# Respacing of the early gate products that fill the tensor engine during attention

A Trainium2 kernel in raw Bass, reviewed for correctness before it was run.

## The reference

~~~python
import math
import jax
import jax.numpy as jnp
from jax import lax
import numpy as np
D_MODEL = 1024
BATCH = 1
SEQ = 128
DEPTH = 2
DEC_BATCH = 1
DEC_SEQ = 512
PAST_LEN = 256
GRID_W = 64
Q_BLOCK = 128
CHUNK = 32
ROPE_THETA = 10000.0
EPS = 1e-6
LB_FLOOR = 1e-30
N_MOD = 6
N_BRANCH = 4
BRANCH_W = D_MODEL // 4
A_HEADS = 4
A_KV_HEADS = 2
A_HEAD_DIM = BRANCH_W // A_HEADS
C_HEADS = 4
C_HEAD_DIM = BRANCH_W // (2 * C_HEADS)
B_HEADS = 4
B_KEY_DIM = BRANCH_W // B_HEADS
B_VAL_DIM = BRANCH_W // B_HEADS
D_HEADS = 4
D_KEY_DIM = BRANCH_W // (2 * D_HEADS)
D_VAL_DIM = BRANCH_W // D_HEADS
D_GATE_RANK = 16
D_GATE_TAU = 16.0
D_FF = 11 * D_MODEL // 4
CONV_WIDTH = 3
IN_SPLITS = (
    A_HEADS * A_HEAD_DIM, A_KV_HEADS * A_HEAD_DIM, A_KV_HEADS * A_HEAD_DIM,
    2 * C_HEADS * C_HEAD_DIM, 2 * C_HEADS * C_HEAD_DIM, 2 * C_HEADS * C_HEAD_DIM,
    B_HEADS * B_KEY_DIM, B_HEADS * B_VAL_DIM, B_HEADS * B_KEY_DIM, B_HEADS * B_KEY_DIM, B_HEADS * B_VAL_DIM,
    D_HEADS * D_KEY_DIM, D_HEADS * D_KEY_DIM, D_HEADS * D_VAL_DIM, D_HEADS * D_VAL_DIM, D_GATE_RANK, D_GATE_RANK,
    N_BRANCH * D_MODEL,
)
IN_WIDTH = sum(IN_SPLITS)
kernel_name = 'hybrid_diffusion_prefix_trunk_step'
def rms_norm(x, g):
    xf = x.astype(jnp.float32)
    y = xf * lax.rsqrt(jnp.mean(xf * xf, axis=-1, keepdims=True) + EPS)
    return (y * g.astype(jnp.float32)).astype(x.dtype)
def axial_rope_tables(n_tokens, head_dim):
    rows = n_tokens // GRID_W
    row = jnp.repeat(jnp.arange(rows), GRID_W).astype(jnp.float32)
    col = jnp.tile(jnp.arange(GRID_W), rows).astype(jnp.float32)
    half = head_dim // 2
    freqs = ROPE_THETA ** (-jnp.arange(0, half, 2, dtype=jnp.float32) / half)
    ang_r = row[:, None] * freqs
    ang_c = col[:, None] * freqs
    ang = jnp.concatenate([ang_r, ang_r, ang_c, ang_c], axis=-1)
    return jnp.cos(ang), jnp.sin(ang)
def apply_rope(x, cos, sin):
    q4 = x.shape[-1] // 4
    xs = x.reshape(x.shape[:-1] + (2, 2, q4))
    rot = jnp.concatenate([-xs[..., 1:2, :], xs[..., 0:1, :]], axis=-2).reshape(x.shape)
    y = x.astype(jnp.float32) * cos[:, None, :] + rot.astype(jnp.float32) * sin[:, None, :]
    return y.astype(x.dtype)
def attend(q, k, v, scale):
    b, tq = q.shape[:2]
    nb = tq // Q_BLOCK
    qb = jnp.moveaxis(q.reshape((b, nb, Q_BLOCK) + q.shape[2:]), 1, 0)
    kf = k.astype(jnp.float32)
    vf = v.astype(jnp.float32)
    def block(qblk):
        s = jnp.einsum('bqgrd,bkgd->bgrqk', qblk.astype(jnp.float32), kf) * scale
        p = jax.nn.softmax(s, axis=-1)
        return jnp.einsum('bgrqk,bkgv->bqgrv', p, vf)
    o = lax.map(block, qb)
    return jnp.moveaxis(o, 0, 1).reshape((b, tq) + o.shape[3:]).astype(q.dtype)
def chunked_gla(q, k, v, log_a, s0):
    bsz, t, h, dk = q.shape
    dv = v.shape[-1]
    n = t // CHUNK
    q, k, log_a = [a.astype(jnp.float32).reshape(bsz, n, CHUNK, h, dk) for a in (q, k, log_a)]
    v = v.astype(jnp.float32).reshape(bsz, n, CHUNK, h, dv)
    cum = jnp.cumsum(log_a, axis=2)
    cum_last = cum[:, :, -1]
    mask = jnp.tril(jnp.ones((CHUNK, CHUNK), dtype=bool))[:, :, None, None]
    diff = cum[:, :, :, None] - cum[:, :, None, :]
    decay = jnp.where(mask, jnp.exp(jnp.where(mask, diff, 0.0)), 0.0)
    scores = jnp.einsum('bnthk,bnshk,bntshk->bnhts', q, k, decay)
    o_intra = jnp.einsum('bnhts,bnshv->bnthv', scores, v)
    q_in = q * jnp.exp(cum)
    k_out = k * jnp.exp(cum_last[:, :, None] - cum)
    def step(s, xs):
        qi, ko, vc, cl = xs
        o = jnp.einsum('bthk,bhkv->bthv', qi, s)
        s = jnp.exp(cl)[..., None] * s + jnp.einsum('bthk,bthv->bhkv', ko, vc)
        return s, o
    xs = tuple(jnp.moveaxis(a, 1, 0) for a in (q_in, k_out, v, cum_last))
    s_final, o_inter = lax.scan(step, s0.astype(jnp.float32), xs)
    o = o_intra + jnp.moveaxis(o_inter, 0, 1)
    return o.reshape(bsz, t, h, dv), s_final
def bidir_gla(q, k_f, k_b, v, la_f, la_b, s0_f, s0_b):
    o_f, s_f = chunked_gla(q, k_f, v, la_f, s0_f)
    flip = lambda a: jnp.flip(a, axis=1)
    o_b, s_b = chunked_gla(flip(q), flip(k_b), flip(v), flip(la_b), s0_b)
    return o_f + flip(o_b), s_f, s_b
def hgrn_forget(z, lb):
    z = z.astype(jnp.float32)
    log_f = jnp.logaddexp(jnp.log(jnp.maximum(lb, LB_FLOOR)), jnp.log1p(-lb) + jax.nn.log_sigmoid(z))
    k = (1.0 - lb) * jax.nn.sigmoid(-z)
    return k, log_f
def conv_ffn(h, w_up, conv_w, conv_b, w_down):
    u = h @ w_up
    pad = CONV_WIDTH // 2
    t = u.shape[1]
    up = jnp.pad(u, ((0, 0), (pad, pad), (0, 0)))
    u = sum(up[:, j:j + t] * conv_w[j] for j in range(CONV_WIDTH)) + conv_b
    a, g = jnp.split(u, 2, axis=-1)
    return (jax.nn.silu(g) * a) @ w_down
def trunk_layer(x, cond, ctx, p, lam_init):
    bsz, t, _ = x.shape
    dt = x.dtype
    mod = jax.nn.silu(cond) @ p['w_ada'] + p['b_ada']
    sh1, sc1, g1, sh2, sc2, g2 = [m[:, None, :] for m in jnp.split(mod, N_MOD, axis=-1)]
    h = rms_norm(x, p['norm1_g']) * (1 + sc1) + sh1
    z = h @ p['w_in']
    (a_q, a_k, a_v, c_q, c_k, c_v, b_q, b_i, b_ff, b_fb, b_g,
     d_q, d_k, d_v, d_g, d_rf, d_rb, merge_logits) = jnp.split(z, np.cumsum(IN_SPLITS)[:-1].tolist(), axis=-1)
    aq = rms_norm(a_q.reshape(bsz, t, A_HEADS, A_HEAD_DIM), p['a_qn_g'])
    ak = rms_norm(a_k.reshape(bsz, t, A_KV_HEADS, A_HEAD_DIM), p['a_kn_g'])
    av = a_v.reshape(bsz, t, A_KV_HEADS, A_HEAD_DIM)
    cq = rms_norm(c_q.reshape(bsz, t, 2 * C_HEADS, C_HEAD_DIM), p['c_qn_g'])
    ck = rms_norm(c_k.reshape(bsz, t, 2 * C_HEADS, C_HEAD_DIM), p['c_kn_g'])
    cv = c_v.reshape(bsz, t, C_HEADS, 2 * C_HEAD_DIM)
    if ctx is None:
        ctx_out = [ak, av, ck.reshape(bsz, t, C_HEADS, 2, C_HEAD_DIM), cv]
        s_hgrn = jnp.zeros((bsz, 2, B_HEADS, B_KEY_DIM, B_VAL_DIM), jnp.float32)
        s_gla = jnp.zeros((bsz, 2, D_HEADS, D_KEY_DIM, D_VAL_DIM), jnp.float32)
    else:
        ctx_ak, ctx_av, ctx_ck, ctx_cv, s_hgrn, s_gla = ctx
        cos_a, sin_a = axial_rope_tables(t, A_HEAD_DIM)
        cos_c, sin_c = axial_rope_tables(t, C_HEAD_DIM)
        aq = apply_rope(aq, cos_a, sin_a)
        ak = jnp.concatenate([ctx_ak, apply_rope(ak, cos_a, sin_a)], axis=1)
        av = jnp.concatenate([ctx_av, av], axis=1)
        cq = apply_rope(cq, cos_c, sin_c)
        ck = jnp.concatenate([ctx_ck.reshape(bsz, -1, 2 * C_HEADS, C_HEAD_DIM), apply_rope(ck, cos_c, sin_c)], axis=1)
        cv = jnp.concatenate([ctx_cv, cv], axis=1)
    y_a = attend(aq.reshape(bsz, t, A_KV_HEADS, A_HEADS // A_KV_HEADS, A_HEAD_DIM), ak, av,
                 A_HEAD_DIM ** -0.5).reshape(bsz, t, BRANCH_W)
    cq = cq.reshape(bsz, t, C_HEADS, 2, C_HEAD_DIM)
    ck = ck.reshape(bsz, -1, C_HEADS, 2, C_HEAD_DIM)
    o1 = attend(cq[:, :, :, 0:1], ck[:, :, :, 0], cv, C_HEAD_DIM ** -0.5)
    o2 = attend(cq[:, :, :, 1:2], ck[:, :, :, 1], cv, C_HEAD_DIM ** -0.5)
    lq1, lk1, lq2, lk2 = p['c_lambda'].astype(jnp.float32)
    lam = jnp.exp(jnp.sum(lq1 * lk1)) - jnp.exp(jnp.sum(lq2 * lk2)) + lam_init
    y_c = (rms_norm((o1 - lam * o2)[:, :, :, 0], p['c_subln_g']) * (1.0 - lam_init)).reshape(bsz, t, BRANCH_W)
    bq = jax.nn.silu(b_q).reshape(bsz, t, B_HEADS, B_KEY_DIM)
    bi = b_i.reshape(bsz, t, B_HEADS, B_VAL_DIM)
    lb = p['b_lb'].reshape(2, B_HEADS, B_KEY_DIM)
    kb_f, lf_f = hgrn_forget(b_ff.reshape(bsz, t, B_HEADS, B_KEY_DIM), lb[0])
    kb_b, lf_b = hgrn_forget(b_fb.reshape(bsz, t, B_HEADS, B_KEY_DIM), lb[1])
    o_b, sb_f, sb_b = bidir_gla(bq, kb_f, kb_b, bi, lf_f, lf_b, s_hgrn[:, 0], s_hgrn[:, 1])
    y_b = (rms_norm(o_b, p['b_norm_g']) * jax.nn.silu(b_g.reshape(bsz, t, B_HEADS, B_VAL_DIM))).reshape(bsz, t, BRANCH_W)
    dq = d_q.reshape(bsz, t, D_HEADS, D_KEY_DIM) * D_KEY_DIM ** -0.5
    dk = d_k.reshape(bsz, t, D_HEADS, D_KEY_DIM)
    dv = d_v.reshape(bsz, t, D_HEADS, D_VAL_DIM)
    la_f, la_b = [(jax.nn.log_sigmoid((r @ p['d_alpha_w'][i] + p['d_alpha_b'][i]).astype(jnp.float32))
                   / D_GATE_TAU).reshape(bsz, t, D_HEADS, D_KEY_DIM) for i, r in enumerate((d_rf, d_rb))]
    o_d, sd_f, sd_b = bidir_gla(dq, dk, dk, dv, la_f, la_b, s_gla[:, 0], s_gla[:, 1])
    y_d = (rms_norm(o_d, p['d_norm_g']) * jax.nn.silu(d_g.reshape(bsz, t, D_HEADS, D_VAL_DIM))).reshape(bsz, t, BRANCH_W)
    branches = jnp.stack([y_a, y_b, y_c, y_d], axis=2).astype(dt)
    proj = jnp.einsum('btnw,nwd->btnd', branches, p['w_branch'])
    gates = jax.nn.sigmoid(merge_logits.reshape(bsz, t, N_BRANCH, D_MODEL))
    mixed = jnp.sum(gates * proj, axis=2) @ p['w_out']
    x = x + g1 * mixed
    h2 = rms_norm(x, p['norm2_g']) * (1 + sc2) + sh2
    x = x + g2 * conv_ffn(h2, p['w_up'], p['conv_w'], p['conv_b'], p['w_down'])
    if ctx is None:
        ctx_out = ctx_out + [jnp.stack([sb_f, sb_b], axis=1), jnp.stack([sd_f, sd_b], axis=1)]
        return x, ctx_out
    return x, None
def setup_inputs(seed: int = 0) -> dict:
    key = jax.random.key(seed)
    ks = iter(jax.random.split(key, 40))
    def nrm(shape, scale):
        return jax.random.normal(next(ks), shape, jnp.float32) * scale
    def gain(shape):
        return 1.0 + nrm(shape, 0.02)
    return {
        'x_prompt': nrm((BATCH, SEQ, D_MODEL), 1.0),
        'x_sample': nrm((DEC_BATCH, DEC_SEQ, D_MODEL), 1.0),
        'cache_a_k': nrm((DEC_BATCH, DEPTH, PAST_LEN, A_KV_HEADS, A_HEAD_DIM), 1.0),
        'cache_a_v': nrm((DEC_BATCH, DEPTH, PAST_LEN, A_KV_HEADS, A_HEAD_DIM), 1.0),
        'cache_c_k': nrm((DEC_BATCH, DEPTH, PAST_LEN, C_HEADS, 2, C_HEAD_DIM), 1.0),
        'cache_c_v': nrm((DEC_BATCH, DEPTH, PAST_LEN, C_HEADS, 2 * C_HEAD_DIM), 1.0),
        'state_hgrn': nrm((DEC_BATCH, DEPTH, 2, B_HEADS, B_KEY_DIM, B_VAL_DIM), 0.5),
        'state_gla': nrm((DEC_BATCH, DEPTH, 2, D_HEADS, D_KEY_DIM, D_VAL_DIM), 0.5),
        'c': nrm((DEC_BATCH, D_MODEL), 1.0),
        'c_ctx': nrm((D_MODEL,), 1.0),
        'w_ada': nrm((DEPTH, D_MODEL, N_MOD * D_MODEL), 0.5 * D_MODEL ** -0.5),
        'b_ada': nrm((DEPTH, N_MOD * D_MODEL), 0.02),
        'norm1_g': gain((DEPTH, D_MODEL)),
        'norm2_g': gain((DEPTH, D_MODEL)),
        'w_in': nrm((DEPTH, D_MODEL, IN_WIDTH), D_MODEL ** -0.5),
        'a_qn_g': gain((DEPTH, A_HEAD_DIM)),
        'a_kn_g': gain((DEPTH, A_HEAD_DIM)),
        'c_qn_g': gain((DEPTH, C_HEAD_DIM)),
        'c_kn_g': gain((DEPTH, C_HEAD_DIM)),
        'c_lambda': nrm((DEPTH, 4, C_HEAD_DIM), 0.1),
        'c_subln_g': gain((DEPTH, 2 * C_HEAD_DIM)),
        'b_lb_logits': nrm((2, DEPTH, B_HEADS * B_KEY_DIM), 0.5),
        'b_norm_g': gain((DEPTH, B_VAL_DIM)),
        'd_alpha_w': nrm((DEPTH, 2, D_GATE_RANK, D_HEADS * D_KEY_DIM), D_GATE_RANK ** -0.5),
        'd_alpha_b': nrm((DEPTH, 2, D_HEADS * D_KEY_DIM), 0.1),
        'd_norm_g': gain((DEPTH, D_VAL_DIM)),
        'w_branch': nrm((DEPTH, N_BRANCH, BRANCH_W, D_MODEL), BRANCH_W ** -0.5),
        'w_out': nrm((DEPTH, D_MODEL, D_MODEL), D_MODEL ** -0.5),
        'w_up': nrm((DEPTH, D_MODEL, 2 * D_FF), D_MODEL ** -0.5),
        'conv_w': nrm((DEPTH, CONV_WIDTH, 2 * D_FF), CONV_WIDTH ** -0.5),
        'conv_b': nrm((DEPTH, 2 * D_FF), 0.01),
        'w_down': nrm((DEPTH, D_FF, D_MODEL), D_FF ** -0.5),
    }
def reference(x_prompt, x_sample, cache_a_k, cache_a_v, cache_c_k, cache_c_v, state_hgrn, state_gla,
              c, c_ctx, w_ada, b_ada, norm1_g, norm2_g, w_in, a_qn_g, a_kn_g, c_qn_g, c_kn_g,
              c_lambda, c_subln_g, b_lb_logits, b_norm_g, d_alpha_w, d_alpha_b, d_norm_g,
              w_branch, w_out, w_up, conv_w, conv_b, w_down):
    lb_p = jax.nn.softmax(b_lb_logits.astype(jnp.float32), axis=1)
    lb_all = jnp.cumsum(lb_p, axis=1) - lb_p[:, :1]
    y_prompt = x_prompt
    y_sample = x_sample
    collected = [[] for _ in range(6)]
    for l in range(DEPTH):
        p = {
            'w_ada': w_ada[l], 'b_ada': b_ada[l], 'norm1_g': norm1_g[l], 'norm2_g': norm2_g[l],
            'w_in': w_in[l], 'a_qn_g': a_qn_g[l], 'a_kn_g': a_kn_g[l], 'c_qn_g': c_qn_g[l],
            'c_kn_g': c_kn_g[l], 'c_lambda': c_lambda[l], 'c_subln_g': c_subln_g[l],
            'b_lb': lb_all[:, l], 'b_norm_g': b_norm_g[l], 'd_alpha_w': d_alpha_w[l],
            'd_alpha_b': d_alpha_b[l], 'd_norm_g': d_norm_g[l], 'w_branch': w_branch[l],
            'w_out': w_out[l], 'w_up': w_up[l], 'conv_w': conv_w[l], 'conv_b': conv_b[l],
            'w_down': w_down[l],
        }
        lam_init = 0.8 - 0.6 * math.exp(-0.3 * l)
        y_prompt, ctx_l = trunk_layer(y_prompt, c_ctx[None, :], None, p, lam_init)
        cached = (cache_a_k[:, l], cache_a_v[:, l], cache_c_k[:, l], cache_c_v[:, l],
                  state_hgrn[:, l], state_gla[:, l])
        y_sample, _ = trunk_layer(y_sample, c, cached, p, lam_init)
        for acc, arr in zip(collected, ctx_l):
            acc.append(arr)
    new_cache_a_k, new_cache_a_v, new_cache_c_k, new_cache_c_v, new_state_hgrn, new_state_gla = [
        jnp.stack(acc, axis=1) for acc in collected]
    return (y_prompt, y_sample, new_cache_a_k, new_cache_a_v, new_cache_c_k, new_cache_c_v, new_state_hgrn, new_state_gla)
_drawn_inputs = setup_inputs
def setup_inputs(seed=0):
    import zlib
    import numpy as np
    out = dict(_drawn_inputs(seed))
    spreads = {}
    factors = {'cache_a_k': 8.0,
     'cache_a_v': 6.668,
     'state_hgrn': 8.0,
     'state_gla': 8.0,
     'norm2_g': 6.856,
     'a_qn_g': 8.0,
     'a_kn_g': 7.58,
     'c_qn_g': 8.0,
     'c_kn_g': 2.861,
     'c_lambda': 7.05,
     'c_subln_g': 23.079,
     'b_norm_g': 27.113,
     'd_norm_g': 25.029,
     'conv_b': 8.0,
     'cache_c_k': 8.0,
     'cache_c_v': 8.0}
    for name, (base, spread) in spreads.items():
        noise = np.random.default_rng([zlib.crc32(name.encode()), seed]).standard_normal(out[name].shape)
        drawn = base * np.exp(spread * noise) if base else spread * noise
        out[name] = jnp.asarray(drawn.astype(out[name].dtype))
    for name, factor in factors.items():
        out[name] = (out[name] * factor).astype(out[name].dtype)
    return out
~~~

## The kernel before

This version passed the check below.

Parts that the change does not touch are left out, as marked.

~~~python
from contextlib import ExitStack
import concourse.bass as bass
from concourse import mybir
F32 = mybir.dt.float32
F32R = mybir.dt.float32r
U8 = mybir.dt.uint8
ALU = mybir.AluOpType
ACT = mybir.ActivationFunctionType
AX = mybir.AxisListType
P = 128
D = 1024
KT = D // P
DEPTH = 2
TS, TC = 512, 128
T = TS + TC
NT = T // P
PAST = 256
FF = 2816
FT = FF // P
EPS = 1e-6
LB_FLOOR = 1e-30
SEG = ((0, TS), (TS, T))
HALF = T // 2
EDGE = 512
HALVES = ((0, HALF, EDGE - HALF), (HALF, T, EDGE))
Z_COLS = 3360
AQ, BG, CQ, DG, AK, CK, BQ, BFF, BFB, BKF, BKB, DQ, DK, DR, DAB, NZ = 0, 2, 4, 6, 8, 9, 11, 13, 15, 17, 19, 21, 22, 23, 24, 25
DAF = DR
MIXT = 8
V_A, V_C, V_B, V_D, NV = 0, 128, 384, 640, 896
(C_BADA, C_N1, C_N2, C_CB, C_AQ, C_AK, C_CQ, C_CK, C_SUB, C_BN, C_DN, C_AB, C_W0, C_W1, C_W2, C_LB, C_COND, C_LC, C_LAM, NCOL) = (
    0, 48, 56, 64, 108, 109, 110, 111, 112, 113, 114, 115, 117, 161, 205, 249, 257, 273, 276, 404)
N_SLOT = 4
N_ADA1, N_ADA_Z, N_ADA = 8, 20, 24
ADA1 = (0, 4, 1, 5, 2, 6, 3, 7)
SLOT_W = 2048
Z_PLAN = [(0, "q", AQ), (1, "kv", AK), (2, "fm", CQ), (3, "fm", CK), (13, "r", DR), (4, "tm", V_C), (5, "silu", BQ),
          (6, "tm", V_B), (7, "ff", BFF), (8, "ff", BFB), (9, "silu", BG), (10, "dqk", DQ), (11, "tm", V_D), (12, "silu", DG)]
NC_Z = len(Z_PLAN)
QK_AT = 4
# ... lines 41 to 49 left out
Z_TILES, V_TURNS, U_Z = [], [], []
EV_ADA, EV_Z = [], [[] for _ in range(DEPTH)]
CHUNK_ADA, CHUNK_Z = [], [[] for _ in range(DEPTH)]
CHUNK0, EV0 = [], []
ADA_JOBS = [(0, s) for s in ADA1]
ADA_AFTER = [[], []]
def z_order():
    g = u = 0
    for c in range(NC_Z):
        tiles = z_tiles(c)
        Z_TILES.append([])
        V_TURNS.append([])
        for kind, dst, j in tiles:
            Z_TILES[c].append((g, kind, dst, j))
            U_Z.append(u)
            g, u = g + 1, u + 1
        for kind, dst, j in tiles:
            if kind == "v":
                V_TURNS[c].append((g, dst, j))
                U_Z.append(None)
                g = g + 1
    return g, u
G_MIX, U_MIX = z_order()
N_LATE, N_EV_LATE = 6 + 24 + 4 + 4 + 22 + 16, 126
def layer_order():
    chunk = ev = len(ADA_JOBS)
    for a in range(len(ADA_JOBS)):
        CHUNK_ADA.append(a)
        EV_ADA.append(a)
    for l in range(DEPTH):
        jobs = [(l, s) for s in range(N_ADA1, N_ADA_Z)] + ([(l + 1, s) for s in range(N_ADA1)] if l + 1 < DEPTH else [])
        EV_Z[l] = [None] * G_MIX
        for c in range(NC_Z):
            CHUNK_Z[l].append(chunk if l + c else None)
            chunk += 1 if l + c else 0
            ADA_AFTER[l].append([])
            for n, (g, kind, dst, j) in enumerate(Z_TILES[c]):
                EV_Z[l][g] = ev
                ev += 1
                if jobs and (c or n) and (l == 0 or n):
                    ADA_AFTER[l][c].append((n, len(ADA_JOBS)))
                    ADA_JOBS.append(jobs.pop(0))
                    CHUNK_ADA.append(chunk)
                    EV_ADA.append(ev)
                    chunk, ev = chunk + 1, ev + 1
            for g, dst, j in V_TURNS[c]:
                EV_Z[l][g] = ev
                ev += 1
        assert not jobs, jobs
        CHUNK0.append(chunk)
        EV0.append(ev)
        chunk, ev = chunk + N_LATE, ev + N_EV_LATE
layer_order()
ADA_SET = 4
def ada_row(a):
    return 0 if a < N_ADA1 else (a - N_ADA1) % ADA_SET
def ada_turns(a):
    return a + 1 if a < N_ADA1 else N_ADA1 + (a - N_ADA1) // ADA_SET + 1
ADA_DONE = [sum(len(x) for y in ADA_AFTER[:l] for x in y) + len(ADA1) for l in range(DEPTH + 1)]
MERGE = [(it, n) for it in (0, 1, 2, 3, 5, 7, 4, 6) for n in (0, 2)] + [(it, 1) for it in range(KT)]
N_IN, N_EARLY = 24, 6
G_D, EV_D = G_MIX + 2 * N_IN, 2 * N_IN
C_EARLY, C_MIX, C_D, C_OUT, C_UP, C_DOWN = 0, 6, 30, 34, 38, 60
G_OUT, G_UP, G_DOWN = G_D + 10, G_D + 18, G_D + 62
U_IN, U_D, U_OUT, U_UP, U_DOWN, N_UNITS = (U_MIX + u for u in (6, 30, 34, 42, 86, 102))
EV_MIX, EV_OUT, EV_UP, EV_DOWN = 0, 58, 66, 110
USES_Z = [(G_MIX + 1) // 2, G_MIX // 2, 0, 0]
USES_IN = [N_IN, N_IN, 0, 0]
USES = [u + a + n for u, a, n in zip(USES_Z, USES_IN, (18, 18, 17, 17))]
LEAD, LEAD2 = 3, 2
UNITS_AT = []
def unit_order():
    nxt = LEAD
    chunk = [c for c in range(NC_Z) for _ in Z_TILES[c]]
    for c in range(NC_Z):
        for n, (g, kind, _, _) in enumerate(Z_TILES[c]):
            UNITS_AT.append([])
            done = U_Z[g] - (1 if kind == "t4" else 0)
            while nxt < U_MIX and nxt <= done + LEAD and chunk[nxt] <= c + (2 if c + 1 == QK_AT and n == 1 else 1):
                UNITS_AT[-1].append(nxt)
                nxt += 1
    assert nxt == U_MIX
unit_order()
STEPS = 4096
QK_TILES = [(AQ, C_AQ, 64), (AQ + 1, C_AQ, 64), (AK, C_AK, 64), (CQ, C_CQ, 32), (CQ + 1, C_CQ, 32),
            (CK, C_CK, 32), (CK + 1, C_CK, 32)]
NQK = len(QK_TILES)
ATT = [(AQ + j, (0, 64), 64, AK, 0, (V_A, V_A + 64), j) for j in range(2)] + \
      [(CQ + h // 2, (64 * (h % 2), 64 * (h % 2) + 32), 32, CK + h // 2, 1 + h // 2, (V_C + 64 * h,), 2 + h // 2) for h in range(4)]
NS = len(ATT)
GLA = [(BQ, (BKF, BKB), (BFF, BFB), BG, V_B, 64, 1, C_BN), (BQ + 1, (BKF + 1, BKB + 1), (BFF + 1, BFB + 1), BG + 1, V_B + 128, 64, 1, C_BN),
       (DQ, (DK, DK), (DAF, DAB), DG, V_D, 32, 2, C_DN)]
LEVELS = 7
NG = NT * NS
GATE_FILL, FIRST_FILL = ((1, 1), (1, 5), (0, 2), (4, 2)), 8
TURN0 = [8 * (g // NS) + (0, 2, 4, 5, 6, 7)[g % NS] for g in range(NG)] + [8 * NT]
NTURN = 8 * NT
NPASS = LEVELS + 1
NGRP = sum(g[6] for g in GLA)
NSC = NGRP * 2 * NPASS
BLOCKS = [("start", 0)]
FILL = [4]
for _x, _g in enumerate(GLA):
    for _b in range(2 * _g[6] * NPASS):
        BLOCKS.append((_x, _b))
        FILL.append(3 if _g[6] == 1 else (3, 3, 3, 4)[_b % 4])
    for _b, _n in zip(("turn", "states", "outputs", "squares"), ((2, 3, 1, 0), (3, 4, 3, 0), (4, 4, 6, 6))[_x]):
        BLOCKS.append((_x, _b))
        FILL.append(_n)
assert sum(FILL) == 10 * N_IN, sum(FILL)
AT = {b: n for n, b in enumerate(BLOCKS)}
def d_gate(it):
    return 5 * (it - N_EARLY)
def d_branch(j):
    return 1 + j + j // 4
def level_blocks(p):
    n = 64 if p == LEVELS else 32
    return [(slice(b * n, b * n + n), slice(c * n, c * n + n)) for b, c in ((b, b ^ 1 if p >= LEVELS - 1 else b) for b in range(P // n))]
def done_before(n):
    return sum(FILL[:n]) // 10
def halves_before(g):
    return min(2 * N_EARLY, (FIRST_FILL + sum(sum(GATE_FILL[i % 4]) for i in range(g))) // KT)
def keys(i):
    return 1 if i == NT - 1 else (TS + PAST) // P
class Chain:
    def __init__(self, sem):
        self.sem, self.n, self.base = sem, 0, 0
    def layer(self, l):
        self.l, self.n, self.base = l, 0, l * STEPS
    def mark(self, ins):
        self.n += 1
        ins.then_inc(self.sem, 1)
    def settle(self, eng):
        eng.wait_ge(self.sem, self.base + self.n)
    def enter(self, it, per):
        self.n0, self.per, self.base = self.n, per, self.l * STEPS - per + it * per
    def leave(self, count):
        assert self.n - self.n0 == self.per, (self.n - self.n0, self.per)
        self.n, self.base = self.n0 + count * self.per, self.l * STEPS
    def end(self, eng):
        assert self.n <= STEPS, self.n
        if self.n < STEPS:
            eng.sem_inc(self.sem, STEPS - self.n)
def build(nc, A, O):
    ctx = ExitStack()
    with ctx:
        def sb(name, shape, dt=F32):
            return ctx.enter_context(nc.sbuf_tensor(name, shape, dt))
        def both(name, shape):
            with nc.sbuf_tensor(name, shape, F32) as plain:
                pass
            return plain, sb(name + "_split", shape, F32R)
        def sem(name):
            return ctx.enter_context(nc.semaphore(name))
        BIG, BIG_R = both("BIG", [P, KT * T])
        HH, HH_R = both("HH", [P, KT, T])
        HL, HL_R = both("HL", [P, KT, T])
        RING, RING_R = both("RING", [P, N_SLOT, SLOT_W])
        WHI, WHI_R = both("WHI", [P, 4096])
        ZT, ZT_R = both("ZT", [P, NZ, T])
        V, V_R = both("V", [P, NT * NV])
        WORK, WORK_R = both("WORK", [P, 3200])
        CONST, CONST_R = both("CONST", [P, 6 * P])
        MASK = sb("MASK", [P, NPASS, P], U8)
        CACHE, CACHE_R = both("CACHE", [P, 3 * PAST + 2 * V_B])
        KTC = CACHE[:, 0:3 * PAST].rearrange("p (a n) -> p a n", a=3)
        VC = CACHE[:, 3 * PAST:].rearrange("p (t n) -> p t n", t=2)
        FIN = CACHE[:, 0:384].rearrange("p (a b n) -> p a b n", a=2, b=3)
        ST = sb("ST", [P, 2, 3, NT, 64])
        COLS = sb("COLS", [P, NCOL])
        MOD = sb("MOD", [P, 48, 2])
        MODN = sb("MODN", [P, 16, 2])
        A1 = sb("A1", [P, KT, 2])
        A2 = sb("A2", [P, KT, 2])
        SC_AT = 2 * ADA_SET - 2
        SC32 = sb("SC32", [P, KT, 32 + SC_AT])
        SEL = sb("SEL", [P, 2 * ADA_SET])
        LBE = sb("LBE", [P, 2, 2, 2])
        LBM = sb("LBM", [P, 2, 2])
        LBF = sb("LBF", [P, 2, 2])
        OML = sb("OML", [P, 2, 2])
        NLAM = sb("NLAM", [P, 1])
        WAL = sb("WAL", [32, 2, P])
        SUBG = sb("SUBG", [P, 1])
        EPSC = sb("EPSC", [P, 1])
        NMX = sb("NMX", [P, 3, 2])
        SUMS = sb("SUMS", [P, 3, 2])
        RCP = sb("RCP", [P, 3, 2])
        QG = sb("QG", [P, 2])
        DEC = sb("DEC", [P, 2, NT])
        PS = ctx.enter_context(nc.psum_tensor("PS", [P, 4, 1024], F32))
        XD = nc.dram_tensor("x_kept", [P, KT * T], F32).ap()
        LOGITS = nc.dram_tensor("gates_kept", [P, N_EARLY, T], F32).ap()
        IDENT, ONES, BLK64, BLK32, ROTA, ROTC = (CONST[:, i * P:(i + 1) * P] for i in range(6))
        BLK64_R, BLK32_R, ROTA_R, ROTC_R = (CONST_R[:, i * P:(i + 1) * P] for i in range(2, 6))
        BLK64 = BLK64_R.bitcast(F32)
        MASK_IN = ZT[:, 23:25, :].rearrange("p a t -> p (a t)")[:, 0:NPASS * P]
        XT = BIG[:].rearrange("p (k t) -> p k t", k=KT)
        cosA, sinA, cosC, sinC = (BIG[:, i * TS:(i + 1) * TS] for i in range(4))
        TMP = [BIG[:, 2048 + i * T:2048 + (i + 1) * T] for i in range(2)]
        VT = [BIG[:, 3328 + i * T:3328 + (i + 1) * T] for i in range(2)]
        PROB = [[BIG[:, 768 * (2 * b + m):768 * (2 * b + m + 1)] for m in range(2)] for b in range(3)]
        PROBT = [WHI[:, 768 * b:768 * b + 768] for b in range(4)]
        SCORE = BIG[:, 0:2560].rearrange("p (h n t) -> p h n t", h=4, n=NT)
        KM = [BIG[:, 2560:3200], BIG[:, 3200:3840]]
        KOT = BIG[:, 3840:5120].rearrange("p (d i n) -> p d i n", d=2, i=NT)
        SQ = [WORK[:, 0:T], WORK[:, T:2 * T]]
        SQ_HI, SQ_LO = [BIG_R[:, 3328 + i * T:3328 + (i + 1) * T] for i in range(2)], [WORK_R[:, 0:T], WORK_R[:, T:2 * T]]
        ROT_HI, ROT_LO = BIG_R[:, 4608:5120], BIG_R[:, 2048 + T:2048 + T + TS]
        SQ_SUM = WORK[:, 3 * T:4 * T]
        XN = [WORK[:, 0:T], WORK[:, T:2 * T], WORK[:, 3 * T:4 * T]]
        RSTD = [WORK[:, 2 * T:3 * T], WORK[:, 3 * T:4 * T]]
        FB = [[WORK[:, (2 * b + h) * T:(2 * b + h + 1) * T] for h in range(2)] for b in range(2)]
        YSQ, YRSTD = WORK[:, 0:T], WORK[:, T:2 * T]
        KO = WORK[:, 2 * T:4 * T].rearrange("p (d t) -> p d t", d=2)
        ROW = [WORK[:, 2560 + 256 * b:2816 + 256 * b] for b in range(2)]
        LMS = WORK[:, 3152:3154]
        SG = WORK[:, 3136:3152].rearrange("p (a b) -> p a b", a=2)
        LPR = WORK[:, 3072:3136].rearrange("p (a n) -> p a n", a=2)
        QM = [RING[:, b, 1280:1280 + T] for b in range(2)]
        SX = RING[:, 2:4, 1280:1280 + T]
        W_APART = WHI_R[:, 2816:3840]
        W4 = [WHI_R[:, 2048:3072], WHI_R[:, 0:1024], WHI_R[:, 1024:2048]]
        W2 = [WHI_R[:, 1408 * b:1408 * b + 1408] for b in range(2)]
        W_OUT = W2 + [W_APART]
        V_AC = V[:, 0:NT * V_B].rearrange("p (i n) -> p i n", i=NT)
        V_BD = V[:, NT * V_B:].rearrange("p (i n) -> p i n", i=NT)
        M_HI = [V_R[:, T * k:T * (k + 1)] for k in range(7)] + [CACHE_R[:, 384:384 + T]]
        Y_HI = [[V_R[:, 0:T], V_R[:, T:2 * T]], [ZT_R[:, 18, :], ZT_R[:, 19, :]], [V_R[:, 2 * T:3 * T], M_HI[7]], [ZT_R[:, 23, :], ZT_R[:, 24, :]]]
        Y_AT = [0, 4, 2, 6]
        GATE = [WHI[:, 2816 + T * b:2816 + T * (b + 1)] for b in range(2)]
        GATED = WORK[:, 2560:3200]
        D_GATED = [GATED, WORK[:, 0:T]]
        LOGIT = [WORK[:, T * b:T * (b + 1)] for b in (0, 1, 2, 3, 0, 4)]
        GATE_D = [None, None, KM[0], KM[1]] + [WORK[:, T * b:T * (b + 1)] for b in (2, 3)] + GATE
        W_EARLY = WHI_R[:, 3072:4096]
        OUT_G = [[ZT[:, BQ, :]], [ZT[:, BQ + 1, :]], [ZT[:, DQ, :], ZT[:, DK, :]]]
        D_HI = [V_R[:, T * k:T * (k + 1)] for k in range(7)] + [HH_R[:, k, :] for k in range(KT)] + [HL_R[:, k, :] for k in range(7)]
# ... lines 288 to 301 left out
        half_gate, half_kept, gates_in, gate_ready, gate_used = (sem(n) for n in ("half_gate", "half_kept", "gates_in", "gate_ready", "gate_used"))
        gate_sent = [sem(f"gate_sent{n}") for n in range(N_EARLY)]
        pe_done = sem("pe_done")
        gemm_free = [sem(f"gemm_free{i}") for i in range(4)]
# ... lines 306 to 321 left out
        N_PARAM = 16 * 7
        N_STORE = 16 * 2
# ... lines 324 to 327 left out
        ATT_OUT = PS[:, 3, 0:512].rearrange("p (b a t) -> p b a t", b=2, t=P)
        HALF_GATE = PS[:, 3, 512:512 + HALF]
# ... lines 330 to 347 left out
        MS_AT = [2] + [use(g + 6)[0] for g in (G_OUT, G_DOWN, G_OUT)]
        LATE = [ZT[:, t:t + 4, :].rearrange("p a t -> p (a t)")[:, 0:2048] for t in (0, 4, 16, 20)]
        LATE_ROW = [pair(use(G_OUT + 4)[0])[:, 512 * h:512 * h + 256] for h in range(2)]
        LATE_COLUMNS = pair(use(G_OUT + 7)[0])[:, 0:16]
# ... lines 352 to 371 left out
        FIRST, FIRST_R = (z[:, 13:17, :].rearrange("p a t -> p (a t)")[:, 0:SLOT_W].rearrange("p (k n) -> p k n", n=256) for z in (ZT, ZT_R))
# ... lines 373 to 382 left out
        def _(sp):
# ... lines 384 to 392 left out
            for l in range(DEPTH):
                EARLY, MIX, LAST, OUT, UP, DOWN = (CHUNK0[l] + c for c in (C_EARLY, C_MIX, C_D, C_OUT, C_UP, C_DOWN))
# ... lines 395 to 450 left out
                def send_gate(n):
                    sp.wait_ge(half_kept, l * 2 * N_EARLY + 2 * n + 2)
                    sp.dma_start(LOGITS[:, n, :], LOGIT[n]).then_inc(gate_sent[n], 16)
                for n in range(N_EARLY):
                    gate_chunk(EARLY + n, n)
                    if n >= 4:
# ... lines 457 to 462 left out
                sp.wait_ge(ko_turned, l * 6 + 6)
                for n in range(N_EARLY):
                    sp.wait_ge(gate_sent[n], l * 16 + 16)
                    sp.dma_start(gate_d(n), LOGITS[:, n, :]).then_inc(gates_in, 16)
# ... lines 467 to 506 left out
        def _(pe):
# ... lines 508 to 510 left out
            for l in range(DEPTH):
                EARLY, MIX, LAST, OUT, UP, DOWN = (CHUNK0[l] + c for c in (C_EARLY, C_MIX, C_D, C_OUT, C_UP, C_DOWN))
# ... lines 513 to 598 left out
                    pe.wait_ge(rot_lo, l * NQK + (i + 1))
                    turn_by = ROTA_R if hd == 64 else ROTC_R
                    pe.matmul(pair(3)[:, 0:TS], turn_by, ROT_HI, start=True, stop=False)
                    pe.matmul(pair(3)[:, 0:TS], turn_by, ROT_LO, start=False, stop=True).then_inc(qk_rot, 1)
                def decay(d):
                    if d:
                        pe.wait_ge(al_lin, l * 2 + 1)
                    else:
                        pe.wait_ge(qk_rstd, l * NQK + NQK)
                        wait_taken(pe, l, z_index(DR))
                    wide(pair(2), WAL[:, d, :], ZT[0:32, DR, :], True, True).then_inc(al_full, 1)
                def two_products(g, weights, ready, hi=h_hi, lo=h_lo, in_ring=True):
                    for n in range(2):
                        wait_room(pe, l, g + n)
                    for k in range(KT):
                        ready(k)
                        for n, (w_hi, w_lo) in enumerate(weights):
                            ins = block_product(use(g + n)[0], w_hi[:, k, :], w_lo[:, k, :], hi(k), lo(k), k == 0, k == KT - 1, in_ring and k + n == 0)
                            if k == KT - 1:
                                ins.then_inc(pe_done, 1)
                def values(c, g, tiles):
                    u = U_Z[Z_TILES[c][0][0]]
                    for n, i in enumerate(tiles):
                        out, ti = pair(use(g)[0])[:, 256 * n:256 * n + 256], slice(i * P, (i + 1) * P)
                        for k in range(KT):
                            w_hi, w_lo = w_z(u + k // 4, 256)[:, k % 4, :], z_raw(RING_R, l, c, k // 4)[:, k % 4, :]
                            release(pe.matmul(out, h_hi(k)[:, ti], w_hi, start=k == 0, stop=False), i + k == 0)
                            pe.matmul(out, h_lo(k)[:, ti], w_hi, start=False, stop=False)
                            ins = pe.matmul(out, h_hi(k)[:, ti], w_lo, start=False, stop=k == KT - 1)
                    ins.then_inc(pe_done, 1)
                def z_ready(k):
                    among_first(k)
                    pe.wait_ge(h_ready, l * 16 + (k + 1))
                turned = None
                for c in range(NC_Z):
                    if c == QK_AT:
                        pe.wait_ge(params_in, (l + 1) * N_PARAM)
                    for n, (g, kind, dst, j) in enumerate(Z_TILES[c]):
                        lo_ready(U_Z[g])
                        if kind in ("t4", "t1"):
                            wait_room(pe, l, g)
                            lo_ready(U_Z[Z_TILES[c][1][0]])
                            values(c, g, range(4) if kind == "t4" else (4,))
                        elif c:
                            wait_room(pe, l, g)
                            product(use(g)[0], w_z(U_Z[g]), z_raw(RING_R, l, c, j), h_hi, h_lo, KT, n == 0)
                        elif n:
                            two_products(g - 1, [(w_z(i), z_raw(RING_R, l, c, i)) for i in range(2)], z_ready, in_ring=l > 0)
                            if l == 0:
                                pe.wait_ge(mod_ready, 4)
                        for at, a in ADA_AFTER[l][c]:
                            if at == n:
                                if turned is not None:
                                    ada_turn(turned)
                                ada(a, n < len(Z_TILES[c]) - 1)
                                turned = a if ada_row(a) == ADA_SET - 1 else None
                    if 0 <= c - QK_AT - 1 < NQK:
                        head_mean_square(c - QK_AT - 1)
                    if 0 <= c - QK_AT - 2 < NQK:
                        rotate(c - QK_AT - 2)
                    if c == 12:
                        decay(0)
                    for n, (g, dst, j) in enumerate(V_TURNS[c]):
                        of = next(t[0] for t in Z_TILES[c] if t[3] == j)
                        wait_taken(pe, l, of)
                        wait_room(pe, l, g)
                        for i in range(NT):
                            last = pe.transpose(pair(use(g)[0])[:, i * P:(i + 1) * P], VT[j][:, i * P:(i + 1) * P], IDENT)
                        last.then_inc(pe_done, 1)
                decay(1)
                if turned is not None:
                    ada_turn(turned)
                def gate_parts():
                    for n in range(N_EARLY):
                        w_hi, w_lo = tiles_of(W_EARLY), raw(RING_R, EARLY + n, 0, P, P, KT)
                        for h, (a, b, _) in enumerate(HALVES):
                            if h == 0:
                                lo_ready(U_MIX + n)
                            if n + h:
                                pe.wait_ge(half_kept, l * 2 * N_EARLY + 2 * n + h)
                            for k in range(KT):
                                release(pe.matmul(HALF_GATE, w_hi[:, k, :], h_hi(k)[:, a:b], start=k == 0, stop=False), h + k == 0)
                                pe.matmul(HALF_GATE, w_hi[:, k, :], h_lo(k)[:, a:b], start=False, stop=False)
                                ins = pe.matmul(HALF_GATE, w_lo[:, k, :], h_hi(k)[:, a:b], start=False, stop=k == KT - 1)
                                if k == KT - 1:
                                    ins.then_inc(half_gate, 1)
                                yield
                gates = gate_parts()
                def gate_fill(g, n):
                    for _ in range(GATE_FILL[g % 4][n]):
                        next(gates, None)
                pe.wait_ge(mod_ready, (5, 7)[l])
                for _ in range(FIRST_FILL):
                    next(gates)
                pe.wait_ge(al_lin, l * 2 + 2)
                pe.wait_ge(qk_done, l * NQK + NQK)
                wait_taken(pe, l, G_MIX - 1)
                wait_taken(pe, l, G_MIX - 2)
                def scores(g):
                    i, u = divmod(g, NS)
                    q, r0, rows, k, kc = ATT[u][:5]
                    if g:
                        pe.wait_ge(p_ready, l * 2 * NG + 2 * g)
                    r = [slice(a, a + rows) for a in r0]
                    ti = slice(i * P, (i + 1) * P)
                    if i == NT - 1:
                        for m in range(2):
                            pe.matmul(pair(m)[:, 0:P], ZT[r[m], q, ti], ZT[r[m], k, TS:T], start=True, stop=True).then_inc(s_full, 1)
                        return
                    for m in range(2):
                        pe.matmul(pair(m)[:, 0:TS], ZT[r[m], q, ti], ZT[r[m], k, 0:TS], start=True, stop=True)
                    for m in range(2):
                        pe.matmul(pair(m)[:, TS:TS + PAST], ZT[r[m], q, ti], KTC[r[m], kc, :], start=True, stop=True).then_inc(s_full, 1)
                def turn(g, second):
                    if not 0 <= g < NG:
                        return
                    t = TURN0[g] + second
                    if t == TURN0[g + 1]:
                        return
                    pe.wait_ge(normed_p, l * NTURN + (t + 1))
                    if t:
                        pe.wait_ge(pt_kept, l * NTURN + t)
                    for k in range(keys(g // NS)):
                        last = pe.transpose(pair(2)[:, k * P:(k + 1) * P], PROB[g % 3][second][:, k * P:(k + 1) * P], IDENT)
                    last.then_inc(pt_full, 1)
                def weigh(g):
                    if not 0 <= g < NG or g % NS in (2, 4):
                        return
                    i, u = divmod(g, NS)
                    t = TURN0[g + 1] - 2
                    vs = ATT[u][5] if u < 2 else ATT[u - 1][5] + ATT[u][5]
                    pe.wait_ge(pt_kept, l * NTURN + (t + 2))
                    if g and u in (0, 3):
                        pe.wait_ge(o_taken, l * 2 * NT + (2 * i if u == 0 else 2 * i + 1))
                    for k in range(keys(i)):
                        for e, v in enumerate(vs):
                            vals = value(NT - 1, v) if i == NT - 1 else value(k, v) if k < 4 else VC[:, k - 4, v:v + 64]
                            last = pe.matmul(ATT_OUT[64 * e:64 * e + 64, ATT[u][6] // 2, ATT[u][6] % 2, :], vals, PROBT[(t + e) % 4][:, k * P:(k + 1) * P],
                                             start=k == 0, stop=k == keys(i) - 1)
                    last.then_inc(pv_done, 1)
                for g in range(NG + 3):
                    if g < NG:
                        scores(g)
                    turn(g - 2, 1)
                    weigh(g - 3)
                    gate_fill(g, 0)
                    turn(g - 1, 0)
                    gate_fill(g, 1)
                for _ in gates:
                    pass
                pe.wait_ge(half_kept, (l + 1) * 2 * N_EARLY)
                pe.wait_ge(o_taken, l * 2 * NT + 2 * NT)
                def mix_weights(m):
                    return tiles_of(W2[m % 2][:, 0:1280]), raw(RING_R, MIX + m, 0, P, P, 10)
                def merge_parts():
                    for m in range(N_IN):
                        n, g = MERGE[m][1], G_MIX + 2 * m
                        w_hi, w_lo = mix_weights(m)
                        wait_room(pe, l, g)
                        lo_ready(U_IN + m)
                        for k in range(KT):
                            ins = block_product(use(g)[0], w_hi[:, k, :], w_lo[:, k, :], h_hi(k), h_lo(k), k == 0, k == KT - 1, k == 0)
                            if k == KT - 1:
                                ins.then_inc(pe_done, 1)
                            yield
                        wait_room(pe, l, g + 1)
                        if m == 0:
                            pe.wait_ge(crstd_ready, l * 2 + 2)
                        for k in range(2):
                            pe.wait_ge(y_lo, l * 8 + (Y_AT[n] + k + 1))
                            ins = block_product(use(g + 1)[0], w_hi[:, KT + k, :], w_lo[:, KT + k, :], Y_HI[n][k], ZT_R[:, 2 * n + k, :], k == 0, k == 1, False)
                            if k == 1:
                                ins.then_inc(pe_done, 1)
                            yield
                parts = merge_parts()
                def fill(x, b):
                    for _ in range(FILL[AT[x, b]]):
                        next(parts)
                def mean_square_c(j):
# ... lines 778 to 787 left out
                for x, (q, _, a, gate, vb, rows, groups, _) in enumerate(GLA):
                    before = sum(g[6] for g in GLA[:x])
                    for p in range(NPASS):
                        pe.wait_ge(lvl_ready, l * 3 * NPASS + (x * NPASS + p + 1))
# ... lines 792 to 846 left out
                for h in range(2):
                    g = G_D + d_gate(N_EARLY + h)
                    wait_room(pe, l, g)
                    lo_ready(U_D + 2 * h)
# ... lines 851 to 925 left out
        def _(act):
# ... lines 927 to 941 left out
            for l in range(DEPTH):
                EARLY, MIX, LAST, OUT, UP, DOWN = (CHUNK0[l] + c for c in (C_EARLY, C_MIX, C_D, C_OUT, C_UP, C_DOWN))
# ... lines 944 to 1117 left out
                def gates_kept(count):
                    nonlocal halves
                    while halves < count:
                        n, h = divmod(halves, 2)
                        act.wait_ge(half_gate, l * 2 * N_EARLY + halves + 1)
                        if h and n + 1 < N_EARLY:
                            early_unit(n + 1)
                        if n == 4 and h == 0:
# ... lines 1126 to 1128 left out
                def exponentials(g):
                    n = keys(g // NS) * P
                    for m in range(2):
                        act.wait_ge(nmax_ready, l * 2 * NG + (2 * g + m + 1))
                        if g >= 3:
                            act.wait_ge(pt_full, l * NTURN + min(TURN0[g - 3] + m + 1, TURN0[g - 2]))
                        act.activation(PROB[g % 3][m][:, 0:n], pair(m)[:, 0:n], ACT.Exp, bias=NMX[:, g % 3, m:m + 1],
                                       accum_out=SUMS[:, g % 3, m:m + 1]).then_inc(p_ready, 1)
                def keep_turned(g, second):
                    if not 0 <= g < NG:
                        return
                    n, t = keys(g // NS) * P, TURN0[g] + second
                    if t == TURN0[g + 1]:
                        return
# ... lines 1143 to 1146 left out
                act.wait_ge(al_ready, l * 2 + 2)
                for g in range(NG + 3):
                    gates_kept(halves_before(g))
                    keep_turned(g - 2, 1)
                    if g < NG:
                        exponentials(g)
                    keep_turned(g - 1, 0)
                gates_kept(2 * N_EARLY)
                def mix_unit(m):
                    width = 1280 if m < N_IN else 1024
# ... lines 1157 to 1194 left out
                for x, g in enumerate(GLA):
                    before = sum(y[6] for y in GLA[:x])
                    gates_before(AT[x, "turn"])
                    for d in range(2):
# ... lines 1199 to 1246 left out
                def last_gate(it):
                    g = G_D + d_gate(it)
                    act.activation(GATE[it - N_EARLY], acc(use(g)[0]), ACT.Sigmoid).then_inc(gemm_free[use(g)[0]], 1)
                act.wait_ge(gates_in, (l + 1) * 16 * N_EARLY)
                parked(0)
                parked(1)
# ... lines 1253 to 1361 left out
        def _(v):
# ... lines 1363 to 1374 left out
            for l in range(DEPTH):
                EARLY, MIX, LAST, OUT, UP, DOWN = (CHUNK0[l] + c for c in (C_EARLY, C_MIX, C_D, C_OUT, C_UP, C_DOWN))
# ... lines 1377 to 1552 left out
                for d in range(2):
                    v.wait_ge(al_log, l * 2 + (d + 1))
                    nv.scalar_tensor_tensor(out=TMP[d], in0=TMP[d], scalar=0.0, in1=SQ[d], op0=ALU.min, op1=ALU.subtract).then_inc(al_cut, 1)
                def maxima(g):
                    for m in range(2):
                        v.wait_ge(s_full, l * 2 * NG + (2 * g + m + 1))
                        nv.tensor_reduce(NMX[:, g % 3, m:m + 1], pair(m)[:, 0:keys(g // NS) * P], AX.X, ALU.max, negate=True).then_inc(nmax_ready, 1)
                def normalise(g):
                    i, u = divmod(g, NS)
                    p = [PROB[g % 3][m][:, 0:keys(i) * P] for m in range(2)]
                    r = [RCP[:, g % 3, m:m + 1] for m in range(2)]
                    v.wait_ge(p_ready, l * 2 * NG + (2 * g + 2))
                    link(nv.reciprocal(RCP[:, g % 3, :], SUMS[:, g % 3, :]))
                    if u < 2:
# ... lines 1567 to 1576 left out
                early = 1
                for g in range(NG + 1):
                    while early < N_EARLY and 2 * early <= halves_before(g - 1):
                        early_lo(early)
                        early += 1
                    if g % NS == 5:
                        outputs(g // NS, 0)
                    if g > NS and g % NS == 3:
                        outputs(g // NS - 1, 1)
                    if g:
                        normalise(g - 1)
                    if g < NG:
                        maxima(g)
                assert early == N_EARLY
                outputs(NT - 1, 1)
                def norm_c(j):
# ... lines 1593 to 1646 left out
                def normed_outputs(x, grp):
                    _, _, _, gate, _, _, _, gain = GLA[x]
                    g0 = sum(g[6] for g in GLA[:x]) + grp
                    v.wait_ge(go_rstd, l * NGRP + (g0 + 1))
                    link(nv.tensor_tensor(YRSTD, OUT_G[x][grp], YRSTD, ALU.mult))
                    nv.scalar_tensor_tensor(out=ZT[:, gate + grp, :], in0=YRSTD, scalar=COLS[:, gain:gain + 1],
                                            in1=ZT[:, gate + grp, :], op0=ALU.mult, op1=ALU.mult).then_inc(gy_kept, 1)
                for x, (q, ks, a, gate, vb, rows, groups, gain) in enumerate(GLA):
                    first = sum(g[6] for g in GLA[:x]) * 2 * NPASS
                    if x:
                        v.wait_ge(ko_turned, l * 6 + 2 * x)
# ... lines 1658 to 1663 left out
                    for m in range(LEVELS):
# ... lines 1665 to 1693 left out
                        for d in range(2):
                            R = half(ZT[:, a[d], :], 1 - d)
# ... lines 1696 to 1729 left out
                def gate_branch(j):
                    g = G_D + d_branch(j)
                    p = use(g)[0]
                    if j < N_EARLY:
                        v.wait_ge(gate_ready, l * N_EARLY + j + 1)
                    else:
                        wait_taken(v, l, G_D + d_gate(j))
# ... lines 1737 to 1855 left out
def shape_constants():
    import numpy as np
    def rope(hd):
# ... lines 1859 to 1861 left out
        col = np.tile(np.arange(64), TS // 64).astype(np.float32)
        r, c = row[:, None] * freqs, col[:, None] * freqs
        ang = np.concatenate([r, r, c, c], axis=-1)
        return [np.tile(f(ang).T, (P // hd, 1)).astype(np.float32) for f in (np.cos, np.sin)]
# ... lines 1866 to 1884 left out
def kernel(**inputs):
# ... lines 1886 to 1892 left out
    def twice(x):
        return np.tile(x, (1, P // x.shape[1]))[:, :, None]
# ... lines 1895 to 1928 left out
    A = {k: nc.dram_tensor(f"in_{k}", x.shape, mybir.dt.from_np(x.dtype), kind="ExternalInput").ap() for k, x in arrays.items()}
    O = {k: nc.dram_tensor(f"out_{k}", s, F32, kind="ExternalOutput").ap() for k, s in outs.items()}
# ... lines 1931 to 1942 left out
~~~

## The change

While attention runs, the tensor engine interleaves twelve half-tile gate products, of eight steps each, between scores, transposes and value products. The change replaces the four-step repeating `GATE_FILL` pattern, which used up the work by turn 22, with a per-turn table. The table gives three steps per turn on average over the 24 sample turns and two per turn over the cheap prompt turns. The gate work then covers the whole attention loop instead of its first two thirds, and `halves_before` reads the same table so that ScalarE and VectorE follow.

~~~diff
--- before.py
+++ after.py
@@ -140,9 +140,10 @@
 GLA = [(BQ, (BKF, BKB), (BFF, BFB), BG, V_B, 64, 1, C_BN), (BQ + 1, (BKF + 1, BKB + 1), (BFF + 1, BFB + 1), BG + 1, V_B + 128, 64, 1, C_BN),
        (DQ, (DK, DK), (DAF, DAB), DG, V_D, 32, 2, C_DN)]
 LEVELS = 7
 NG = NT * NS
-GATE_FILL, FIRST_FILL = ((1, 1), (1, 5), (0, 2), (4, 2)), 8
+FIRST_FILL = 8
+GATE_FILL = [((0, 2), (1, 3), (0, 2), (1, 3))[_g % 4] if _g < 4 * NS else (1, 1) for _g in range(NG + 2)] + [(0, 0)]
 TURN0 = [8 * (g // NS) + (0, 2, 4, 5, 6, 7)[g % NS] for g in range(NG)] + [8 * NT]
 NTURN = 8 * NT
 NPASS = LEVELS + 1
 NGRP = sum(g[6] for g in GLA)
@@ -167,9 +168,9 @@
     return [(slice(b * n, b * n + n), slice(c * n, c * n + n)) for b, c in ((b, b ^ 1 if p >= LEVELS - 1 else b) for b in range(P // n))]
 def done_before(n):
     return sum(FILL[:n]) // 10
 def halves_before(g):
-    return min(2 * N_EARLY, (FIRST_FILL + sum(sum(GATE_FILL[i % 4]) for i in range(g))) // KT)
+    return min(2 * N_EARLY, (FIRST_FILL + sum(sum(GATE_FILL[i]) for i in range(g))) // KT)
 def keys(i):
     return 1 if i == NT - 1 else (TS + PAST) // P
 class Chain:
     def __init__(self, sem):
@@ -684,9 +685,9 @@
                                     ins.then_inc(half_gate, 1)
                                 yield
                 gates = gate_parts()
                 def gate_fill(g, n):
-                    for _ in range(GATE_FILL[g % 4][n]):
+                    for _ in range(GATE_FILL[g][n]):
                         next(gates, None)
                 pe.wait_ge(mod_ready, (5, 7)[l])
                 for _ in range(FIRST_FILL):
                     next(gates)
~~~

## The check

The check is the build for the chip, then a run in the instruction-level simulator with its race detector on. The run must end, and the outputs must be finite and agree with the reference within bounds. The ways it can end:

A. it passes
B. a data race: two accesses to the same memory (SBUF, PSUM or DRAM) that nothing orders, a PSUM bank conflict among them
C. a semaphore race: a wait that different increments can meet, or an increment or clear that is not ordered with a wait and can change what the wait sees
D. deadlock or hang: instructions wait on each other for ever, whether the build finds the cycle, the simulator stops, or the run times out
E. NaN or inf turns up in an output or on the way
F. wrong values: finite, but they differ from the reference by more than the check allows
G. a read of memory that was never written or still holds another tile's data, or an access out of bounds
H. the build refuses the kernel: no space, an operand or instruction that the hardware rules do not allow, or a check of the builder such as low-precision accumulation
I. the chip stops the program with an error

## The review, before the run

**Totals and indices.** `GATE_FILL` has NG + 2 + 1 = 33 entries, and the PE loop `for g in range(NG + 3)` reads 0 to 32, so no index is out of range. Steps: `FIRST_FILL` 8, then 24 turns at 12 per four (72), then eight turns at 2 (16). That makes 96 = 12 halves × KT. `halves_before(29)` = (8+82)//8 = 11, so `assert early == N_EARLY` holds. `halves_before(32)` = 12.

**PSUM and buffers.** `HALF_GATE` is the upper bank of pair 3 and `ATT_OUT` the lower, so they do not share a bank. Each half after the first waits on `half_kept`, so the bank is not overwritten early. `W_EARLY` is a single buffer; ScalarE refills it through `early_unit(n + 1)` only after `half_gate` shows the second half of tile n done. `LOGIT` slots depend on counts, not on turn numbers. No new race is visible, and the arithmetic and its order are unchanged.

**Cross-engine order.** This is the doubtful place. Let S(g) be the fill steps before turn g. Half j begins at fill step 8(j−1)+1. An even half 2n first executes `lo_ready(U_MIX + n)`, which needs VectorE's `early_lo(n)`. VectorE issues that in the first turn g with `2 * early <= halves_before(g - 1)`, at the head of the turn. To get there it must finish `maxima(g - 1)`, which waits on `s_full` from PE's `scores(g - 1)`. So PE may wait for half 2n no earlier than its own turn g−1.

The old pattern summed to 2, 6, 2, 6, so each half ended exactly at a turn's end and the next began a turn later. The new sums are 2, 4, 2, 4, so a half can end and the next begin inside one turn.

Even halves:
- Half 2, step 9: PE turn 3. S(3)=8, so VectorE turn 4, which needs `scores(3)`. Safe.
- Half 4, step 25: PE turn 8. S(8)=24, so VectorE turn 9, which needs `scores(8)`. Safe.
- Half 6, step 41: S(13)=38. Turn 13 is (1, 3): slot 0 does step 39, and slot 1 does 40, 41 and 42. Step 40 completes half 5. Step 41 opens half 6 (n=3, h=0) in the same `gate_fill(13, 1)` and blocks on `lo_ready(U_MIX + 3)`.
  - `halves_before(13)` = 46//8 = 5 and `halves_before(14)` = 50//8 = 6, so `early_lo(3)` runs at the head of VectorE turn 15.
  - VectorE must first pass `maxima(14)`, which waits for `s_full` of 29 and 30.
  - Those come from `scores(14)`, which follows step 41 in PE's own stream.
- Half 8, step 57: PE turn 19, S(19)=56, VectorE turn 20. Safe.
- Half 10, step 73: PE turn 24, S(24)=72, VectorE turn 25. Safe.

Half 6 closes a cycle: PE in turn 13 waits for VectorE's `early_lo(3)`, while VectorE in turn 14 waits for PE's `scores(14)`. ScalarE cannot break it. It reaches turn 14, keeps half 5 and rounds tile 3's weights, then stops at `nmax_ready` for turn 14. Only the loop shown calls `early_lo` for tiles 1 to 5, so nothing else supplies the low part. Layer 0 already stops here.

Odd halves need only `half_kept`. Half 3 (step 17) and half 9 (step 65) also begin in the turn in which the preceding half ends, turns 5 and 21. ScalarE keeps that preceding half at the head of turn 6 or 22. Before that it needs `keep_turned(g - 1, 0)`, whose `turn(g - 1, 0)` PE issues before slot 1, and `exponentials(g)`, whose scores are already issued. Both are safe. Halves 1, 5, 7 and 11 begin at or after a turn-aligned boundary and are safe.

**Least trust.** The (1, 3) entry at turn 13 against `halves_before(g - 1)` in the VectorE loop. The table was balanced by its total, not checked for where the eight-step boundaries fall.

Chances: A 5%, B 2%, C 1%, D 89%, E 0.5%, F 1%, G 0.5%, H 0.5%, I 0.5%.

Forecast: D.

## The result

The version deadlocked.

~~~text
DeadlockException: Deadlock detected!
simulate(): machine quiescent with 17 timeline(s) still parked — deadlock:
  core 0 I-17575: parked on SemWait { wait: SyncWait { sync_type: semaphore, id: 183, ant_name: Some("pt_full"), wait_mode: sem_ge_imm, wait_value: Some(18), wait_reg: None }, receive_overhead_ns: 4 }
  core 0 I-20249: parked on SemWait { wait: SyncWait { sync_type: semaphore, id: 179, ant_name: Some("s_full"), wait_mode: sem_ge_imm, wait_value: Some(29), wait_reg: None }, receive_overhead_ns: 7 }
  core 0 I-20251: parked on DeviceAcquire { device: Engine { engine: DVE, component: WAIT_STAGE }, role: OTHER, parts: DeviceParts { mask: 65535, mode: 0 } }
  core 0 I-20253: parked on DeviceAcquire { device: Engine { engine: DVE, component: WAIT_STAGE }, role: OTHER, parts: DeviceParts { mask: 65535, mode: 0 } }
  core 0 I-20255: parked on DeviceAcquire { device: Engine { engine: DVE, component: WAIT_STAGE }, role: OTHER, parts: DeviceParts { mask: 65535, mode: 0 } }
  core 0 I-20257: parked on DeviceAcquire { device: Engine { engine: DVE, component: WAIT_STAGE }, role: OTHER, parts: DeviceParts { mask: 65535, mode: 0 } }
  core 0 I-20259: parked on DeviceAcquire { device: Engine { engine: DVE, component: WAIT_STAGE }, role: OTHER, parts: DeviceParts { mask: 65535, mode: 0 } }
  core 0 I-20261: parked on DeviceAcquire { device: Engine { engine: DVE, component: WAIT_STAGE }, role: OTHER, parts: DeviceParts { mask: 65535, mode: 0 } }
  core 0 I-20263: parked on DeviceAcquire { device: Engine { engine: DVE, component: WAIT_STAGE }, role: OTHER, parts: DeviceParts { mask: 65535, mode: 0 } }
  core 0 I-20265: parked on DeviceAcquire { device: Engine { engine: DVE, component: WAIT_STAGE }, role: OTHER, parts: DeviceParts { mask: 65535, mode: 0 } }
  core 0 I-20273: parked on DeviceAcquire { device: Engine { engine: DVE, component: ISSUE_QUEUE }, role: OTHER, parts: DeviceParts { mask: 65535, mode: 0 } }
  core 0 I-207: parked on SemWait { wait: SyncWait { sync_type: semaphore, id: 106, ant_name: Some("slot_freed"), wait_mode: sem_ge_imm, wait_value: Some(48), wait_reg: None }, receive_overhead_ns: 0 }
  core 0 I-23719: parked on SemWait { wait: SyncWait { sync_type: semaphore, id: 96, ant_name: Some("barrier_Pool_Activation_PE_DVE_SP_gather"), wait_mode: sem_ge_imm, wait_value: Some(4), wait_reg: None }, receive_overhead_ns: 8 }
  core 0 I-3210: parked on SemWait { wait: SyncWait { sync_type: semaphore, id: 211, ant_name: Some("lo_made"), wait_mode: sem_ge_imm, wait_value: Some(31)
~~~

## The repair

A later version passed the same check. Against the failing version:

~~~diff
--- before.py
+++ after.py
@@ -136,19 +136,19 @@
 NQK = len(QK_TILES)
 ATT = [(AQ + j, (0, 64), 64, AK, 0, (V_A, V_A + 64), j) for j in range(2)] + \
       [(CQ + h // 2, (64 * (h % 2), 64 * (h % 2) + 32), 32, CK + h // 2, 1 + h // 2, (V_C + 64 * h,), 2 + h // 2) for h in range(4)]
 NS = len(ATT)
 GLA = [(BQ, (BKF, BKB), (BFF, BFB), BG, V_B, 64, 1, C_BN), (BQ + 1, (BKF + 1, BKB + 1), (BFF + 1, BFB + 1), BG + 1, V_B + 128, 64, 1, C_BN),
        (DQ, (DK, DK), (DAF, DAB), DG, V_D, 32, 2, C_DN)]
 LEVELS = 7
 NG = NT * NS
 FIRST_FILL = 8
-GATE_FILL = [((0, 2), (1, 3), (0, 2), (1, 3))[_g % 4] if _g < 4 * NS else (1, 1) for _g in range(NG + 2)] + [(0, 0)]
+GATE_FILL = [(0, 2), (1, 3), (0, 2)] + 4 * [(0, 3), (1, 2), (0, 4), (1, 2), (0, 3)] + 7 * [(1, 1)] + 2 * [(0, 1)] + [(0, 0)]
 TURN0 = [8 * (g // NS) + (0, 2, 4, 5, 6, 7)[g % NS] for g in range(NG)] + [8 * NT]
 NTURN = 8 * NT
 NPASS = LEVELS + 1
 NGRP = sum(g[6] for g in GLA)
 NSC = NGRP * 2 * NPASS
 BLOCKS = [("start", 0)]
 FILL = [4]
 for _x, _g in enumerate(GLA):
     for _b in range(2 * _g[6] * NPASS):
~~~

## Why

**The fault.** It lies between the new `GATE_FILL` table on TensorE and `while early < N_EARLY and 2 * early <= halves_before(g - 1):` on VectorE. Call S(g) the number of fill steps before turn g, with `FIRST_FILL` apart. Half 0 is `FIRST_FILL`, and half j begins at fill step 8(j−1)+1.

Half 6 (n=3, h=0) begins at step 41. The new sums repeat 2, 4, 2, 4, so S(13) = 38, and turn 13 holds (1, 3). Slot 0 does step 39. Slot 1 does step 40, which ends half 5, and then step 41. Step 41 resumes the generator at `lo_ready(U_MIX + n)` with n=3.

**The order on each engine.**
- TensorE: `gate_fill(13, 1)` stands before `scores(14)` and before `turn(12, 1)`, the first two calls of turn 14.
- VectorE: `halves_before(13)` = 46 // 8 = 5, which is below 6, and `halves_before(14)` = 50 // 8 = 6. So `early_lo(3)` stands at the head of turn 15, after `maxima(14)`.

TensorE therefore waits at step 41 for low parts that VectorE makes only after `maxima(14)`. VectorE waits in `maxima(14)` for scores that TensorE issues only after step 41.

**The message.**
- `maxima` waits for `l * 2 * NG + (2 * g + m + 1)`. The parked `s_full` value of 29 gives l=0, g=14, m=0. The DVE timelines at `WAIT_STAGE` are queued on the same engine.
- `pt_full` 18: `TURN0[12]` is 16, so `turn(12, 1)` has t=17 and makes the 18th increment, in TensorE's turn 14. ScalarE reaches `keep_turned(12, 1)` in its own turn 14. That function's wait is in left-out lines. The other place that yields 18 is `exponentials(15)` with m=1, which comes later and cannot have been reached.
- `lo_made` 31: `Z_COLS` = 3360 is 13 × 256 + 32. If each wide chunk has two tiles and "r" has one, `U_MIX` is 27, and unit `U_MIX + 3` would be the 31st. `z_tiles` and `lo_ready` are left out, so this is a matching reading, not a proof.

**Why the old table passed.** Its sums 2, 6, 2, 6 put S(10) at 40, so half 6 opened turn 10, after `scores(10)`. The last scores VectorE then needed before the head of its turn 11 were those for `maxima(10)`.

**The repair.** Only the `GATE_FILL` line changes; the total stays 88 fill steps over 33 entries. The new leading three entries sum to 8, and each of the four blocks of five turns sums to 16. So S(3), S(8), S(13), S(18) and S(23) are 8, 24, 40, 56 and 72, and every even half after half 0 starts with the first step of a turn. For half 6, `halves_before(13)` is now 6. `early_lo(3)` then comes at the head of VectorE's turn 14 and the last scores needed before it are those for `maxima(13)`, which precede the fill of turn 13.

Odd halves 3, 5, 7 and 9 now begin inside a (0, 4) turn. All four steps there follow `turn(g - 1, 0)`, so ScalarE can reach the next `gates_kept` and release `half_kept`.

This cures the cycle; no wait was removed or loosened. The tail entries `7 * [(1, 1)] + 2 * [(0, 1)]` complete the count of 88 and start half 11 at the first step of turn 27. They have no part in the cycle.

**Not settled.** The printed message is cut off after `lo_made`. What parks on `slot_freed` 48 is not shown; it fits a follower of the stall.

## On a chip

It would hang on a chip too. The code makes each of two in-order engine streams wait for a later instruction of the other, and the Trainium skill's page "Debugging Trainium Hangs" lists an unsatisfiable set of semaphore waits as a usual cause of a kernel hang, ending in an execution timeout. No chip run is shown.

## The review in hindsight

The review was right in both letter and cause. The deciding step was to convert every even half's first step into a TensorE turn and the VectorE turn of its `early_lo`, instead of stopping at the total of 96. It found that "Step 41 opens half 6 (n=3, h=0) in the same `gate_fill(13, 1)`", and it named the `s_full` counts 29 and 30. The run parked on 29.

One detail is wrong. The review says ScalarE "then stops at `nmax_ready` for turn 14". The message shows a wait for `pt_full` 18 instead. In the ScalarE loop `keep_turned(g - 2, 1)` stands before `exponentials(g)`, and its transpose, `turn(g - 2, 1)`, is issued in TensorE's turn 14. The stall is therefore one call earlier. The conclusion that ScalarE cannot break the cycle is unaffected.

## What to carry to other kernels

When filler work is respaced among the turns of a loop, a correct total and in-range indices prove little. Recompute in which turn, and at which point of it, each unit of filler begins and ends. For each wait that opens a unit, place the producing call in its own engine's order, and check that nothing before that call needs work the waiting engine issues later. A schedule function shared by the engines, such as `halves_before`, does not ensure this when one side reads it a turn late.
